# A change to a kernel

A Trainium2 kernel in Tile for eight cores. Each change is traced through the code before it is run; then its result is given, and at the end why.

## The inputs

From the reference program:

~~~python
D_MODEL = 1024
BATCH = 1
SEQ = 256
DEPTH = 2
HEAD_DIM = 64
N_HEADS = D_MODEL // HEAD_DIM
H_DSA = N_HEADS // 2
H_FOX = N_HEADS - H_DSA
D_LATENT = D_MODEL // 8
H_IDX = 8
D_IDX = 64
TOPK_MAX = 256
Q_BLOCK = 128
D_FF = ((8 * D_MODEL // 3 + 127) // 128) * 128
N_BUCKETS = 32
MAX_DISTANCE = 128
EPS = 1e-6
NEG = -1e30
kernel_name = 'hybrid_dsa_fox_macaron'
_drawn_inputs = setup_float32
def setup_float32(seed: int = 0) -> dict:
    key = jax.random.key(0)
    ks = jax.random.split(key, 20)
    in_width = H_DSA * HEAD_DIM + D_LATENT + H_IDX * D_IDX + D_IDX + H_IDX + 3 * H_FOX * HEAD_DIM + H_FOX
    f32 = jnp.float32
    def nrm(k, shape, fan_in):
        return jax.random.normal(k, shape, f32) * (fan_in ** -0.5)
    def gain(k, shape):
        return 1.0 + 0.05 * jax.random.normal(k, shape, f32)
    return {
        'x': jax.random.normal(ks[0], (BATCH, SEQ, D_MODEL), f32),
        'ffn1_norm': gain(ks[1], (DEPTH, D_MODEL)),
        'ffn1_gate': nrm(ks[2], (DEPTH, D_MODEL, D_FF), D_MODEL),
        'ffn1_up': nrm(ks[3], (DEPTH, D_MODEL, D_FF), D_MODEL),
        'ffn1_down': nrm(ks[4], (DEPTH, D_FF, D_MODEL), D_FF),
        'mix_norm': gain(ks[5], (DEPTH, D_MODEL)),
        'w_in': nrm(ks[6], (DEPTH, D_MODEL, in_width), D_MODEL),
        'b_forget': 2.0 + 3.0 * jax.random.uniform(ks[7], (DEPTH, H_FOX), f32),
        'ckv_norm': gain(ks[8], (DEPTH, D_LATENT)),
        'w_uk': nrm(ks[9], (DEPTH, D_LATENT, H_DSA, HEAD_DIM), D_LATENT),
        'w_uv': nrm(ks[10], (DEPTH, D_LATENT, H_DSA, HEAD_DIM), D_LATENT),
        'w_out': nrm(ks[11], (DEPTH, D_MODEL, D_MODEL), D_MODEL),
        'ffn2_norm': gain(ks[12], (DEPTH, D_MODEL)),
        'ffn2_gate': nrm(ks[13], (DEPTH, D_MODEL, D_FF), D_MODEL),
        'ffn2_up': nrm(ks[14], (DEPTH, D_MODEL, D_FF), D_MODEL),
        'ffn2_down': nrm(ks[15], (DEPTH, D_FF, D_MODEL), D_FF),
        'rel_bias': 0.5 * jax.random.normal(ks[16], (N_BUCKETS, H_DSA), f32),
        'final_norm': gain(ks[17], (D_MODEL,)),
    }
def setup_float32(seed=0):
    import zlib
    import numpy as np
    out = dict(_drawn_inputs(seed))
    spreads = {}
    factors = {}
    for name, (base, spread) in spreads.items():
        noise = np.random.default_rng([zlib.crc32(name.encode()), seed]).standard_normal(out[name].shape)
        drawn = base * np.exp(spread * noise) if base else spread * noise
        out[name] = __import__('jax').numpy.asarray(drawn.astype(out[name].dtype))
    for name, factor in factors.items():
        out[name] = (out[name] * factor).astype(out[name].dtype)
    return out
def setup_inputs():
    return {k: jnp.asarray(v).astype(jnp.bfloat16) for k, v in setup_float32(0).items()}
~~~

## The kernel

This version passes the check below. Lines that stand in the diff are not repeated here, as marked.

~~~python
# ... lines 1 to 3 stand in the diff
import concourse.bass as bass
from concourse import mybir
dt = mybir.dt
ALU = mybir.AluOpType
ACT = mybir.ActivationFunctionType
AX = mybir.AxisListType
BF, F32 = dt.bfloat16, dt.float32
NCORE = 8
D = 1024
S = 256
L = 2
FF = 2816
FC = FF // NCORE
KC = D // 128
EPS = 1e-6
NEG = -1e30
TAKEN = -3e38
TOPK = 64
GROUPS = [list(range(NCORE))]
def input_shard_spec():
    ax = ("core_a", "core_b", "hbm")
    return {
        "ffn1_gate": (None, None, ax),
        "ffn1_up": (None, None, ax),
        "ffn1_down": (None, ax, None),
        "ffn2_gate": (None, None, ax),
        "ffn2_up": (None, None, ax),
        "ffn2_down": (None, ax, None),
    }
def _bucket(dist):
    n = np.maximum(dist, 0)
    nf = np.maximum(n, 1).astype(np.float32)
    large = 16 + (np.log(nf / np.float32(16)) / np.float32(math.log(128 / 16)) * np.float32(16)).astype(np.int32)
    return np.where(n < 16, n, np.minimum(large, 31))
def _tables():
    bf = ml_dtypes.bfloat16
    c128 = np.zeros((128, 512), np.float32)
    c128[:, 0:128] = np.eye(128)
    c128[:, 128:256] = 1.0
    q, s = np.arange(128)[:, None], np.arange(128)[None, :]
    c128[:, 256:384] = np.where(s <= q, 0.0, NEG)
    c128[0:16, 384:512] = np.repeat(np.eye(16), 8, axis=1)
    row = np.arange(128)
    par, qr, pair = row // 64, row % 64 // 4, row % 4
    f32 = np.zeros((128, 144), np.float32)
    f32[row, qr] = 1.0
    f32[2 * pair + par, 16 + row] = 1.0
    j = np.arange(384)
    onehot = np.zeros((33, 384), np.float32)
    past = j <= 255
    onehot[_bucket(255 - j)[past], j[past]] = 1.0
    onehot[32, ~past] = NEG
    t = 128 + 16 * np.arange(8)[:, None, None] + np.arange(16)[None, :, None]
    masks = np.where(np.arange(256)[None, None, :] <= t, 0.0, NEG).astype(np.float32)
    return c128.astype(bf), f32, onehot.astype(bf), masks
def kernel(tc, ins, outs):
    nc = tc.nc
    x, out = ins["x"], outs[0]
    pe, ve, ac, po, sy = nc.tensor, nc.vector, nc.scalar, nc.gpsimd, nc.sync
    t128, tf32, tone, tmask = _tables()
    c128_d = nc.inline_tensor(t128, name="c128")
    f32_d = nc.inline_tensor(tf32, name="cf32")
    one_d = nc.inline_tensor(tone, name="conehot")
    mask_d = nc.inline_tensor(tmask, name="cmask")
    pid = sy.partition_id()
    with (
        tc.sbuf_pool(name="const", bufs=1) as cp,
        tc.sbuf_pool(name="weights", bufs=1) as wp,
        tc.sbuf_pool(name="recv", bufs=1) as rp,
        tc.sbuf_pool(name="work", bufs=2) as kp,
        tc.psum_pool(name="psum", bufs=1) as pp,
    ):
        def ctile(shape, dtype, name, pool=cp):
# ... lines 77 to 89 stand in the diff
            ac.dma_start(out=graw[i * 16 : i * 16 + 16, :], in_=ins[n].rearrange("l (c p) -> (l c) p", p=128))
        ac.dma_start(out=graw[48:56, :], in_=ins["final_norm"].rearrange("(c p) -> c p", p=128))
        gains = ctile([128, 7, KC], F32, "gains")
        f32c = ctile([128, 144], F32, "f32c")
        ac.dma_start(out=f32c[:], in_=f32_d[:, :])
        sel, headsel = f32c[:, 0:16], f32c[0:8, 16:144]
        relw = ctile([33, 31 * 8], BF, "relw")
        po.memset(relw[:], 0.0)
        po.memset(relw[32:33, 120:128], 1.0)
        ac.dma_start(out=relw[0:32, 120:128], in_=ins["rel_bias"][:, :])
        negone, posone = ctile([1, 128], F32, "negone"), ctile([1, 128], F32, "posone")
        po.memset(negone[:], -1.0)
        po.memset(posone[:], 1.0)
        epsd, epsc = ctile([128, 1], F32, "epsd"), ctile([128, 1], F32, "epsc")
        po.memset(epsd[:], D * EPS)
        po.memset(epsc[:], 128 * EPS)
        ac.preload_act_table_set("natural_log_exp_and_others")
# ... lines 107 to 116 stand in the diff
            po.memset(G[:, KC * FC:], 0.0)
            po.memset(U[:, KC * FC:], 0.0)
            for k in range(0, KC, 4):
                for t, n in ((G, "gate"), (U, "up")):
                    load(
                        1077,
                        t[:, k * FC : (k + 4) * FC].rearrange("p (c f) -> p c f", c=4),
                        ins[f"ffn{which}_{n}"][l].rearrange("(c p) f -> p c f", p=128)[:, k : k + 4, :],
                    )
            dsrc = ins[f"ffn{which}_down"][l]
            load(795, Dn[:, 0, :], dsrc[0:128])
            load(795, Dn[:, 1, :], dsrc[128:256])
# ... lines 129 to 134 stand in the diff
                W[n] = ctile([128, KC, width], BF, f"W{n}{l}", wp)
            po.memset(W["c"][:, :, 0:64], 0.0)
            for k in range(0, KC, 4):
                load(1589, W["qi"][:, k : k + 4, :], w[:, k : k + 4, 640:1152])
            load(820, W["kw"][:], w[:, :, 1152:1224])
            load(728, W["a"][:, :, 0:64], w[:, :, bass.ds(pid * 64, 64)])
            load(728, W["a"][:, :, 64:128], w[:, :, bass.ds(1224 + pid * 64, 64)])
            load(448, W["c"][:, :, 0:1], w[:, :, bass.ds(2760 + pid, 1)])
            load(728, W["c"][:, :, 64:128], w[:, :, bass.ds(1736 + pid * 64, 64)])
            load(1456, W["g"][:, :, 0:128], w[:, :, 512:640])
            load(728, W["g"][:, :, 128:192], w[:, :, bass.ds(2248 + pid * 64, 64)])
            ukr = ctile([128, 128], BF, f"ukr{l}", wp)
            po.memset(ukr[:, 64:128], 0.0)
            load(91, ukr[:, 0:64], ins["w_uk"][l].rearrange("c h d -> c (h d)")[:, bass.ds(pid * 64, 64)])
            bfg = ctile([1, 1], BF, f"bf{l}", wp)
# ... lines 150 to 155 stand in the diff
            for i in range(2):
                for k in range(0, 8, 4):
                    load(
                        1589,
                        wo[64 * i : 64 * i + 64, k : k + 4],
# ... lines 161 to 170 stand in the diff
                ve.tensor_scalar(W["gc"][:], gc[:], math.sqrt(128.0), None, ALU.mult)
# ... lines 172 to 199 stand in the diff
            shared.append(t[:])
            return t
        AG = [rbuf([128, 8, 128], f"ag{X}") for X in range(2)]
        RS = [[rbuf([128, 8, 64], f"rs{X}{b}") for b in range(2)] for X in range(2)]
        QL = [[rbuf([128, 8, 16], f"ql{l}{X}") for X in range(2)] for l in range(L)]
        OB = [[rbuf([128, 8, 16], f"or{l}{X}") for X in range(2)] for l in range(L)]
        with tc.collective(replica_groups=GROUPS, shared_outs=shared, sems=2 * (1 + 9 * L)) as cc:
            free = list(cc.sems)
            def gather(dst, src):
                sem = free.pop()
                inc = cc.remote_dma_broadcast_einops(dst, src, remote_sem=sem, repeat="R p f -> S p R f")
                cc.wait_inc(sem, inc, acquire=[dst])
            def scatter(dst, src):
# ... lines 213 to 242 stand in the diff
                    return pe.matmul(
# ... lines 244 to 407 stand in the diff
                rc, lc = wk([128, 1], F32, "rc"), wk([128, 1], F32, "lc")
# ... lines 409 to 495 stand in the diff
                        kvs[l] = {
# ... lines 497 to 541 stand in the diff
~~~

## The check

Each version is built for the chip and then run in the instruction-level simulator with its race detector on. The run must end, and the outputs must be finite and agree with the reference within bounds. A version can fail by a data race, a semaphore race, a deadlock, NaN or inf, wrong values, a read of memory that it has not written, or a refusal by the build. The simulator fills memory that was never written with NaN and refuses most reads of bytes that still belong to an earlier tile. Tile gives a tile its slot at its first write; tiles of one tag take their slots in the order in which the code first writes them, while other ready work may be reordered; a deadlock over slots is found when the kernel is built.

## Change 1, to the kernel above

~~~diff
--- before.py
+++ after.py
@@ -1,3 +1,5 @@
+import heapq
+import itertools
 import math
 import ml_dtypes
 import numpy as np
@@ -77,13 +79,22 @@
             return pool.tile(shape, dtype, name=name, tag=name)
         def wk(shape, dtype, name, bufs=2):
             return kp.tile(shape, dtype, name=name, tag=name, bufs=bufs)
-        BUFS = {"gu": 3, "dn": 2, "m": 3}
-        def bank(tag, shape, dtype=F32):
-            return pp.tile(shape, dtype, name=tag, tag=tag, bufs=BUFS[tag])
+        free_banks = list(range(8))
+        in_use = {}
+        def bank(shape, dtype=F32):
+            i = free_banks.pop(0)
+            t = pp.tile(shape, dtype, name=f"bank{i}", tag=f"bank{i}", bufs=1)
+            in_use[id(t)] = (i, t)
+            return t
+        def release(*tiles):
+            for t in tiles:
+                free_banks.append(in_use.pop(id(t))[0])
         xo = ctile([16, 2, D], BF, "xo")
         sy.dma_start(out=xo[:], in_=x[0].rearrange("(two p) d -> p two d", two=2)[bass.ds(pid * 16, 16)])
         c128 = ctile([128, 512], BF, "c128")
         sy.dma_start(out=c128[:], in_=c128_d[:, :])
+        win = ctile([33, 272], BF, "win")
+        sy.dma_start(out=win[:], in_=one_d[:, bass.ds(112 - pid * 16, 272)])
         ident, ones, maskf, selT = c128[:, 0:128], c128[:, 128:256], c128[:, 256:384], c128[0:16, 384:512]
         graw = ctile([56, 128], BF, "graw")
         for i, n in enumerate(("ffn1_norm", "mix_norm", "ffn2_norm")):
@@ -107,10 +118,12 @@
         one8 = ctile([8, 1], F32, "one8")
         po.memset(one8[:], 1.0)
         chunks = []
+        part = [None]
         def load(ns, out_, in_):
             with nc.allow_non_contiguous_dma(reason="columns of a weight"):
-                chunks.append((ns, sy.dma_start(out=out_, in_=in_)))
+                chunks.append((ns, sy.dma_start(out=out_, in_=in_), part[0]))
         def load_ffn(l, which):
+            part[0] = (l, which)
             G = ctile([128, KC * FC + 32], BF, f"G{l}{which}", wp)
             U = ctile([128, KC * FC + 32], BF, f"U{l}{which}", wp)
             Dn = ctile([128, 3, D], BF, f"D{l}{which}", wp)
@@ -129,6 +142,7 @@
             load(596, Dn[0:96, 2, :], dsrc[256:352])
             return G, U, Dn
         def load_mix(l):
+            part[0] = (l, "proj")
             W = {}
             w = ins["w_in"][l].rearrange("(c p) f -> p c f", p=128)
             for n, width in (("qi", 512), ("kw", 72), ("a", 128), ("c", 128), ("g", 192)):
@@ -150,6 +164,7 @@
             load(10, bfg[:], ins["b_forget"][l : l + 1, bass.ds(pid, 1)])
             gc = ctile([128, 128], BF, f"gc{l}", wp)
             load(182, gc[:], ins["ckv_norm"][l : l + 1, :].to_broadcast([128, 128]))
+            part[0] = (l, "out")
             W["uv"] = ctile([128, 512], BF, f"uv{l}", wp)
             load(364, W["uv"][:], ins["w_uv"][l].rearrange("c h d -> c (h d)"))
             W["wo"] = wo = ctile([128, 8, D], BF, f"wo{l}", wp)
@@ -161,10 +176,11 @@
                         ins["w_out"][l][512 * i + 64 * k : 512 * i + 64 * k + 256].rearrange("(h d) f -> d h f", h=4),
                     )
             def finish():
-                pt = bank("m", [128, 128], BF)
+                pt = bank([128, 128], BF)
                 pe.transpose(pt[:], ukr[:], ident)
                 W["uk"] = ctile([128, 128], BF, f"uk{l}", wp)
                 ve.tensor_copy(W["uk"][0:64, :], pt[0:64, :])
+                release(pt)
                 W["bf"] = ctile([1, 1], F32, f"bff{l}", wp)
                 ve.tensor_copy(W["bf"][:], bfg[:])
                 W["gc"] = ctile([128, 128], F32, f"gcf{l}", wp)
@@ -172,28 +188,33 @@
             W["finish"] = finish
             return W
         weights = {(0, 1): load_ffn(0, 1)}
-        win = ctile([33, 272], BF, "win")
-        sy.dma_start(out=win[:], in_=one_d[:, bass.ds(112 - pid * 16, 272)])
+        upfront = len(chunks)
         masks = ctile([16, 256], F32, "masks")
         sy.dma_start(out=masks[:], in_=mask_d[bass.ds(pid, 1), :, :].squeeze(0))
         weights[0, "mix"] = load_mix(0)
-        upfront = len(chunks)
         weights[0, 2] = load_ffn(0, 2)
         weights[1, 1] = load_ffn(1, 1)
         weights[1, "mix"] = load_mix(1)
         weights[1, 2] = load_ffn(1, 2)
         queue = chunks[upfront:]
         def feed(inst, ns):
+            last_event[0] = inst
             while queue and ns > 0:
-                t, d = queue.pop(0)
-                ns -= t
-                tc.add_manual_dep(
-                    d.ins, inst.ins.name, mybir.DependencyInfo(mybir.DependencyClass.Sync, mybir.DependencyReason.DATA),
-                    reason="paced load",
-                )
-        pg_ = bank("m", [128, 56], BF)
+                ns -= queue[0][0]
+                after(inst)
+        def after(inst):
+            tc.add_manual_dep(
+                queue.pop(0)[1].ins, inst.ins.name,
+                mybir.DependencyInfo(mybir.DependencyClass.Sync, mybir.DependencyReason.DATA), reason="paced load",
+            )
+        last_event = [None]
+        def require(p):
+            while any(c[2] == p for c in queue):
+                after(last_event[0])
+        pg_ = bank([128, 56], BF)
         pe.transpose(pg_[:], graw[:], ident[0:56, 0:56])
         ve.tensor_scalar(gains[:].rearrange("p n c -> p (n c)"), pg_[:], 32.0, None, ALU.mult)
+        release(pg_)
         shared = []
         def rbuf(shape, name):
             t = ctile(shape, BF, name, rp)
@@ -213,30 +234,71 @@
                 sem = free.pop()
                 inc = cc.remote_dma_broadcast_einops(dst, src, remote_sem=sem, rearrange="R p S f -> S p R f")
                 cc.wait_inc(sem, inc, acquire=[dst])
-            def norm_gather(h, gain, X, squares=None):
-                sq = squares or wk([128, KC, 16], BF, "sq")
-                done = 4 if squares else 0
+            events, count, pe_free = [], itertools.count(), [0.0]
+            def spawn(thread, t):
+                heapq.heappush(events, (t, next(count), thread))
+            def run():
+                while events:
+                    t, _, thread = heapq.heappop(events)
+                    if t - pe_free[0] > 0.45 and free_banks:
+                        keep_warm(1)
+                        pe_free[0] = max(pe_free[0], t - 0.6) + 0.26
+                    nxt = next(thread, None)
+                    if nxt is not None:
+                        spawn(thread, nxt)
+            def busy(t, d):
+                pe_free[0] = max(pe_free[0], t) + d
+            def keep_warm(n):
+                w = bank([128, 512])
+                for _ in range(n):
+                    pe.matmul(w[:], ident, c128[:], start=True, stop=True)
+                release(w)
+            def norm_gather(h, gain, X, t, then, sq=None):
+                if sq is None:
+                    sq = wk([128, KC, 16], BF, "sq")
+                    done = 0
+                else:
+                    done = 4
+                yield t + 0.1
                 ac.activation(sq[:, done:], h[:, done:], ACT.Square)
                 hg = wk([128, KC, 16], F32, "hg")
                 ve.tensor_tensor(hg[:], h[:], gains[:, gain].unsqueeze(2).to_broadcast([128, KC, 16]), ALU.mult)
-                st = bank("m", [128, 16])
+                yield t + 0.4
+                st = bank([128, 16])
+                busy(t + 0.4, 0.2)
                 for c in range(KC):
                     pe.matmul(st[:], ones, sq[:, c, :], start=(c == 0), stop=(c == KC - 1))
+                yield t + 0.8
                 lg = wk([128, 16], F32, "lg")
                 ac.activation(lg[:], st[:], ACT.Ln, bias=epsd[:])
+                release(st)
                 rstd = wk([128, 16], F32, "rstd")
                 ac.activation(rstd[:], lg[:], ACT.Exp, scale=-0.5)
+                yield t + 1.3
                 hn = wk([128, KC, 16], BF, "hn", 4)
                 ve.tensor_tensor(hn[:], hg[:], rstd[:].unsqueeze(1).to_broadcast([128, KC, 16]), ALU.mult)
                 gather(AG[X][:], hn[:].rearrange("p c t -> p (c t)"))
-                return hn
+                then(hn, t + 3.0)
             def view(X):
                 return AG[X][:].rearrange("p r (c t) -> p r c t", c=KC)
-            def ffn(h, X, W, budget, gain, by_row=False):
+            def silu(gu, act, j, t):
+                yield t
+                n = 128 if j < 2 else 96
+                e = wk([128, 128], F32, "e", 4)
+                ac.activation(e[0:n], gu[0:n, 0, :], ACT.Exp, scale=-1.0)
+                ac.activation(e[0:n], e[0:n], ACT.Ln, bias=1.0)
+                ac.activation(e[0:n], e[0:n], ACT.Exp, scale=-1.0)
+                yield t + 0.95
+                ve.tensor_tensor(e[0:n], e[0:n], gu[0:n, 0, :], ALU.mult)
+                ve.tensor_tensor(act[0:n, j, :], e[0:n], gu[0:n, 1, :], ALU.mult)
+                release(gu)
+            def ffn(h, X, W, part_, budgets, gain, t, then, by_row=False):
                 G, U, Dn = W
+                if part_ in [c[2] for c in queue]:
+                    require(part_)
                 hv = view(X)
                 act = wk([128, 3, 128], BF, "act")
-                gu = [bank("gu", [128, 2, 128]) for _ in range(3)]
+                gu = [None] * 3
                 def project(j, i, c):
                     w = (G, U)[i]
                     o = c * FC + j * 128
@@ -244,164 +306,259 @@
                         gu[j][:, i, :], w[:, o : o + 128], hv[:, :, c, :],
                         start=(i == 0 and c == 0), stop=(c == KC - 1), skip_group_check=True,
                     )
-                def sigmoid(j):
-                    n = 128 if j < 2 else 96
-                    e = wk([128, 128], F32, "e", 6)
-                    ac.activation(e[0:n], gu[j][0:n, 0, :], ACT.Exp, scale=-1.0)
-                    ac.activation(e[0:n], e[0:n], ACT.Ln, bias=1.0)
-                    ac.activation(e[0:n], e[0:n], ACT.Exp, scale=-1.0)
-                    return e
-                def times(j, e, i, out_):
-                    n = 128 if j < 2 else 96
-                    ve.tensor_tensor(out_, e[0:n], gu[j][0:n, i, :], ALU.mult)
-                e = {}
-                steps = [(0, 0), (0, 1), (1, 0), (2, 0), (1, 1), (2, 1)]
                 if by_row:
+                    yield t
+                    gu = [bank([128, 2, 128]) for _ in range(3)]
                     for c in range(KC):
-                        for j, i in steps:
-                            project(j, i, c)
-                for k, (j, i) in enumerate(steps):
-                    if k in (2, 4):
-                        yield
-                    if not by_row:
-                        for c in range(KC):
-                            m = project(j, i, c)
+                        for j in range(3):
+                            m = project(j, 0, c)
+                            project(j, 1, c)
+                            if c == 0 and j == 0:
+                                feed(m, budgets[0])
+                    busy(t, 3.2)
+                    for j in range(3):
+                        spawn(silu(gu[j], act, j, t + 3.4 + 0.75 * j), t + 3.4 + 0.75 * j)
+                    d = t + 4.45
+                else:
+                    for j in range(3):
+                        yield t + 1.05 * j
+                        gu[j] = bank([128, 2, 128])
+                        for i in range(2):
+                            for c in range(KC):
+                                m = project(j, i, c)
+                            if j == 0 and i == 0:
+                                feed(m, budgets[0])
+                        busy(t + 1.05 * j, 1.05)
+                        spawn(silu(gu[j], act, j, t + 1.05 * j + 1.3), t + 1.05 * j + 1.25)
+                    d = t + 3.15
+                pd = [None] * 2
+                for k, at in enumerate((d, d + 0.75, d + 1.5)):
+                    yield at
+                    busy(at, 0.53)
+                    n = 128 if k < 2 else 96
+                    for b in range(2):
                         if k == 0:
-                            feed(m, budget)
-                    n = 128 if j < 2 else 96
-                    if i == 0:
-                        e[j] = sigmoid(j)
-                        times(j, e[j], 0, e[j][0:n])
-                    else:
-                        times(j, e[j], 1, act[0:n, j, :])
-                yield
-                for b in range(2):
-                    pd = bank("dn", [128, 4, 128])
-                    for k in range(3):
-                        n = 128 if k < 2 else 96
+                            pd[b] = bank([128, 4, 128])
                         for i in range(4):
                             c = b * 4 + i
-                            pe.matmul(
-                                pd[:, i, :], Dn[0:n, k, c * 128 : c * 128 + 128], act[0:n, k, :],
+                            m = pe.matmul(
+                                pd[b][:, i, :], Dn[0:n, k, c * 128 : c * 128 + 128], act[0:n, k, :],
                                 start=(k == 0 and i == 0), stop=(k == 2), skip_group_check=True,
                             )
+                feed(m, budgets[1])
+                for b in range(2):
+                    yield d + 2.0 + 0.3 * b
                     dn = wk([128, 8, 4, 16], BF, "dn", 3)
                     for i, eng in ((0, ac.copy), (2, ve.tensor_copy)):
-                        eng(dn[:].rearrange("p s c t -> p c s t")[:, i : i + 2], pd[:, i : i + 2, :].rearrange("p c (s t) -> p c s t", s=8))
+                        eng(dn[:].rearrange("p s c t -> p c s t")[:, i : i + 2], pd[b][:, i : i + 2, :].rearrange("p c (s t) -> p c s t", s=8))
+                    release(pd[b])
                     scatter(RS[X][b][:], dn[:].rearrange("p s c t -> p s (c t)"))
-                yield
                 hn = wk([128, KC, 16], F32, "h", 4)
                 sq = wk([128, KC, 16], BF, "sq")
+                at = d + 3.4
                 for b in range(2):
-                    ps = bank("m", [128, 64])
+                    yield at
+                    busy(at, 0.22)
+                    ps = bank([128, 64])
                     for r in range(8):
                         m = pe.matmul(ps[:], ident, RS[X][b][:, r, :], start=(r == 0), stop=(r == 7))
                         if r == 0 and b == 1:
-                            feed(m, budget)
+                            feed(m, budgets[2])
+                    at += 0.4
+                    yield at
                     part = slice(4 * b, 4 * b + 4)
                     ve.scalar_tensor_tensor(
                         hn[:, part].rearrange("p c t -> p (c t)"), ps[:], 0.5, h[:, part].rearrange("p c t -> p (c t)"), ALU.mult, ALU.add
                     )
+                    release(ps)
                     if b == 0:
                         ac.activation(sq[:, 0:4], hn[:, 0:4], ACT.Square)
-                        yield
-                hb = norm_gather(hn, gain, X, sq)
-                yield
-                return hn, hb
-            def softmax_t(pl, n, name, copy, pauses):
+                yield from norm_gather(hn, gain, X, at + 0.2, lambda hb, t: then(hn, hb, t), sq)
+            def softmax_t(pl, n, name, copy, t, out_):
+                s = n / 256
+                yield t
                 nm = wk([128, 1], F32, name + "nm")
                 ve.tensor_reduce(nm[:], pl[:, 0:n], AX.X, ALU.max, negate=True)
+                yield t + 0.2 + 0.27 * s
                 p = wk([128, 256], BF, name + "p")
                 sm = wk([128, 1], F32, name + "sm")
                 ac.activation(p[:, 0:n], pl[:, 0:n], ACT.Exp, bias=nm[:], accum_out=sm[:])
-                if pauses:
-                    yield
+                release(pl)
+                t += 0.65 + 0.48 * s
+                yield t
                 rs = wk([128, 1], F32, name + "rs")
                 ve.reciprocal(rs[:], sm[:])
                 pn = wk([128, 256], BF, name + "pn")
                 ve.tensor_scalar(pn[:, 0:n], p[:, 0:n], rs[:], None, ALU.mult)
-                pt = bank("m", [128, 256], BF)
+                yield t + 0.5
+                busy(t + 0.5, 0.13)
+                pt = bank([128, 256], BF)
                 for k in range(n // 128):
                     pe.transpose(pt[:, k * 128 : k * 128 + 128], pn[:, k * 128 : k * 128 + 128], ident)
-                ps = wk([128, 256], BF, name + "pt")
-                copy(ps[:, 0:n], pt[:, 0:n])
-                return ps
-            def mix(h, hn, W, kv, X, l, gain):
+                yield t + 0.85
+                copy(out_[:, 0:n], pt[:, 0:n])
+                release(pt)
+            def mix(h, hn, W, kv, X, l, gain, t, then):
                 n = 128 * (X + 1)
                 cols = slice(X * 128, X * 128 + 128)
                 hv = view(X)
                 tv = lambda a: a.rearrange("p (s t) -> p s t", s=8)
-                pq4 = bank("m", [128, 16, 4])
+                O = OB[l][X]
+                top, step, end = ((t + 2.95, 0.66, t + 8.9), (t + 3.3, 0.92, t + 11.4))[X]
+                yield t - 1.35
+                require((l, "proj"))
+                busy(t - 1.35, 1.2)
+                pq4 = bank([128, 16, 4])
                 for j in range(4):
                     for c in range(KC):
                         pe.matmul(pq4[:, :, j], W["qi"][:, c, 128 * j : 128 * j + 128], hn[:, c, :], start=(j == 0 and c == 0), stop=(c == KC - 1), skip_group_check=True)
-                pw8 = bank("m", [8, 16])
+                pw8 = bank([8, 16])
                 for c in range(KC):
                     pe.matmul(pw8[:], W["kw"][:, c, 64:72], hn[:, c, :], start=(c == 0), stop=(c == KC - 1))
+                yield t - 0.2
                 qi = wk([128, 64], BF, "qi")
                 ac.copy(qi[:], pq4[:].rearrange("p t j -> p (t j)"))
+                release(pq4)
+                yield t
                 z = wk([8, 128], F32, "z")
                 ve.tensor_tensor(
                     z[:].rearrange("p (a t j) -> p a t j", a=2, t=16), headsel.rearrange("p (a t j) -> p a t j", a=2, t=16),
                     pw8[:].unsqueeze(1).unsqueeze(3).to_broadcast([8, 2, 16, 4]), ALU.mult,
                 )
-                pw = bank("m", [128, 1])
-                pe.matmul(pw[:], z[:], one8[:], start=True, stop=True)
-                wcol = wk([128, 1], F32, "wcol")
-                ac.copy(wcol[:], pw[:])
-                yield
-                pk = bank("m", [72, 128])
+                release(pw8)
+                pk = bank([72, 128])
+                busy(t, 1.06)
                 for c in range(KC):
                     m = pe.matmul(pk[:], W["kw"][:, c, :], hv[:, :, c, :], start=(c == 0), stop=(c == KC - 1))
                     if c == 0:
                         feed(m, 2200)
+                pw = bank([128, 1])
+                pe.matmul(pw[:], z[:], one8[:], start=True, stop=True)
+                pa = bank([128, 128])
+                for c in range(KC):
+                    pe.matmul(pa[:], W["a"][:, c, :], hv[:, :, c, :], start=(c == 0), stop=(c == KC - 1))
+                yield t + 0.75
+                ac.copy(kv["ki"][64:128, cols], pk[0:64, :])
                 ve.tensor_copy(kv["ki"][0:64, cols], pk[0:64, :])
-                ac.copy(kv["ki"][64:128, cols], pk[0:64, :])
-                pa = bank("gu", [128, 128])
-                for c in range(KC):
-                    pe.matmul(pa[:], W["a"][:, c, :], hv[:, :, c, :], start=(c == 0), stop=(c == KC - 1))
-                prel = bank("m", [128, 256])
+                release(pk)
+                hc = wk([128, KC, 128], BF, "hc")
+                ve.tensor_copy(hc[:].rearrange("p c (r t) -> p c r t", r=8), hv.rearrange("p r c t -> p c r t"))
+                wcol = wk([128, 1], F32, "wcol")
+                ac.copy(wcol[:], pw[:])
+                release(pw)
+                yield t + 1.1
+                busy(t + 1.1, 0.26)
+                prel = bank([128, 256])
                 for a in range(2):
                     hp = slice(64 * a, 64 * a + 64)
                     pe.matmul(prel[hp, 0:n], qi[hp, :], kv["ki"][hp, 0:n], start=True, stop=True)
+                qa = wk([128, 128], BF, "qa")
+                ac.mul(qa[:], pa[:], 0.125)
+                release(pa)
+                yield t + 1.36
+                busy(t + 1.36, 0.53)
+                pc = bank([128, 128])
+                for c in range(KC):
+                    pe.matmul(pc[:], W["c"][:, c, :], hv[:, :, c, :], start=(c == 0), stop=(c == KC - 1))
+                yield t + 1.6
                 rw = wk([128, 256], F32, "rw")
                 ve.tensor_scalar(rw[:, 0:n], prel[:, 0:n], 0.0, wcol[:], ALU.max, ALU.mult)
-                hc = wk([128, KC, 128], BF, "hc")
-                ve.tensor_copy(hc[:].rearrange("p c (r t) -> p c r t", r=8), hv.rearrange("p r c t -> p c r t"))
-                qa = wk([128, 128], BF, "qa")
-                ac.mul(qa[:], pa[:], 0.125)
-                pc = bank("gu", [128, 128])
-                for c in range(KC):
-                    pe.matmul(pc[:], W["c"][:, c, :], hv[:, :, c, :], start=(c == 0), stop=(c == KC - 1))
-                psc = bank("m", [16, 256])
+                release(prel)
+                yield t + 1.9
+                busy(t + 1.9, 0.07)
+                pl = bank([128, 128])
+                pe.matmul(pl[:], W["uk"][0:64, :], qa[0:64, :], start=True, stop=True)
+                yield t + 2.0
+                busy(t + 2.0, 0.53)
+                psc = bank([16, 256])
                 pe.matmul(psc[:, 0:n], sel, rw[:, 0:n], start=True, stop=True)
+                spawn(own_head(pc, pl, qa, hc, hv, W, kv, X, l, t), t + 2.15)
+                yield top - 0.3
                 work = wk([16, 256], F32, "work")
                 ve.tensor_tensor(work[:, 0:n], psc[:, 0:n], masks[:, 256 - n : 256], ALU.add)
-                pl = bank("gu", [128, 128])
-                pe.matmul(pl[:], W["uk"][0:64, :], qa[0:64, :], start=True, stop=True)
+                release(psc)
+                m8 = wk([16, 8], F32, "m8")
+                for r in range(TOPK // 8):
+                    yield top + step * r
+                    ve.max(m8[:], work[:, 0:n])
+                    yield top + step * (r + 0.5)
+                    m = ve.match_replace(work[:, 0:n], m8[:], work[:, 0:n], TAKEN)
+                    if r % 2:
+                        feed(m, 1000)
+                yield end
+                mb = wk([16, 256], BF, "mb")
+                ve.tensor_scalar(mb[:, 0:n], work[:, 0:n], -2e38, NEG, ALU.is_gt, ALU.mult)
+                yield end + 0.02
+                busy(end, 0.4)
+                pq = bank([128, 256])
+                pe.matmul(pq[:, 0:n], qvs[l, X][:], kv["ct"][:, 0:n], start=True, stop=False)
+                pe.matmul(pq[:, 0:n], ident, bias[:, 256 - n : 256], start=False, stop=False)
+                pe.matmul(pq[:, 0:n], selT, mb[:, 0:n], start=False, stop=True)
+                pt = wk([128, 256], BF, "dpt")
+                yield from softmax_t(pq, n, "d", ve.tensor_copy, end + 0.6, pt)
+                t = end + (2.5 if X == 0 else 2.9)
+                yield t
+                busy(t, 0.13)
+                pol = bank([128, 128])
+                for k in range(X + 1):
+                    pe.matmul(pol[:], kv["c"][:, k, :], pt[:, k * 128 : k * 128 + 128], start=(k == 0), stop=(k == X))
+                yield t + 0.3
+                ol = wk([128, 128], BF, "ol")
+                ve.tensor_copy(ol[:], pol[:])
+                release(pol)
+                yield t + 0.6
+                require((l, "out"))
+                busy(t + 0.6, 0.25)
+                po_ = bank([64, 8, 16])
+                olv = ol[:].rearrange("c (t h) -> c h t", h=8)
+                for hh in range(8):
+                    pe.matmul(po_[:, hh, :], W["uv"][:, hh * 64 : hh * 64 + 64], olv[:, hh, :], start=True, stop=True)
+                yield t + 1.0
+                ve.tensor_copy(O[0:64], po_[:])
+                release(po_)
+                yield t + 1.35
+                busy(t + 1.35, 1.75)
+                pw_ = bank([128, KC, 16])
+                for hh in range(8):
+                    for c in range(KC):
+                        pe.matmul(
+                            pw_[:, c, :], W["wo"][:, hh, c * 128 : c * 128 + 128], O[:, hh, :],
+                            start=(hh == 0 and c == 0), stop=(hh == 7), skip_group_check=True,
+                        )
+                yield t + 3.25
+                out_ = wk([128, KC, 16], F32, "h", 4)
+                ve.tensor_tensor(out_[:], pw_[:], h[:], ALU.add)
+                release(pw_)
+                yield from norm_gather(out_, gain, X, t + 3.45, lambda hb, t: then(out_, hb, t))
+            def own_head(pc, pl, qa, hc, hv, W, kv, X, l, t):
+                n = 128 * (X + 1)
+                cols = slice(X * 128, X * 128 + 128)
+                tv = lambda a: a.rearrange("p (s t) -> p s t", s=8)
+                O = OB[l][X]
+                yield t + 2.15
                 QS = wk([128, 8, 16], BF, "QS")
                 ac.copy(QS[:], tv(pl[:]))
+                release(pl)
                 scatter(QL[l][X][:], QS[:])
-                m8 = wk([16, 8], F32, "m8")
-                def top8(rounds):
-                    for r in range(rounds):
-                        ve.max(m8[:], work[:, 0:n])
-                        m = ve.match_replace(work[:, 0:n], m8[:], work[:, 0:n], TAKEN)
-                    feed(m, 1000)
-                yield
-                ac.copy(kv["fk"][64:128, cols], pc[64:128, :])
+                fm = wk([1, 128], F32, "fm")
+                ve.tensor_scalar(fm[:], pc[0:1, :], W["bf"][:], 0.0, ALU.add, ALU.min)
                 fa = wk([1, 128], F32, "fa")
                 ac.activation(fa[:], pc[0:1, :], ACT.Abs, bias=W["bf"][:])
+                ac.copy(kv["fk"][64:128, cols], pc[64:128, :])
+                release(pc)
                 fe = wk([1, 128], F32, "fe")
                 ac.activation(fe[:], fa[:], ACT.Exp, scale=-1.0)
                 fl = wk([1, 128], F32, "fl")
                 ac.activation(fl[:], fe[:], ACT.Ln, bias=1.0)
-                fm = wk([1, 128], F32, "fm")
-                ve.tensor_scalar(fm[:], pc[0:1, :], W["bf"][:], 0.0, ALU.add, ALU.min)
-                top8(1)
-                pgc = bank("dn", [128, 192])
+                yield t + 2.6
+                busy(t + 2.6, 0.8)
+                pgc = bank([128, 192])
                 for c in range(KC):
                     pe.matmul(pgc[:], hc[:, c, :], W["g"][:, c, :], start=(c == 0), stop=(c == KC - 1))
+                yield t + 3.5
+                lf = wk([1, 128], F32, "lf")
+                po.tensor_tensor(lf[:], fm[:], fl[:], ALU.subtract)
+                yield t + 3.65
                 junk = wk([128, 128], BF, "junk")
                 ss = wk([128, 1], F32, "ss")
                 ac.activation(junk[:], pgc[:, 0:128], ACT.Square, accum_out=ss[:])
@@ -409,87 +566,67 @@
                 ac.activation(lc[:], ss[:], ACT.Ln, bias=epsc[:])
                 ac.activation(rc[:], lc[:], ACT.Exp, scale=-0.5)
                 ac.copy(kv["v"][:, X, :], pgc[:, 128:192])
-                lf = wk([1, 128], F32, "lf")
-                ve.tensor_tensor(lf[:], fm[:], fl[:], ALU.subtract)
+                yield t + 4.0
                 init = 0.0 if X == 0 else kv["cum"][0:1, 127:128]
                 ve.tensor_tensor_scan(kv["cum"][0:1, cols], posone[:], lf[:], init, ALU.mult, ALU.add)
-                top8(1)
+                qv = qvs[l, X] = wk([128, 128], BF, "qv")
+                ac.copy(qv[:].rearrange("p (t r) -> p r t", r=8), QL[l][X][:])
+                yield t + 4.6
                 ve.scalar_tensor_tensor(kv["c"][:, X, :], pgc[:, 0:128], rc[:], W["gc"][:], ALU.mult, ALU.mult)
-                pct = bank("m", [128, 128], BF)
-                pe.transpose(pct[:], kv["c"][:, X, :], ident)
-                ac.copy(kv["ct"][:, cols], pct[:])
-                yield
-                pf = bank("gu", [128, 256])
+                release(pgc)
+                busy(t + 4.6, 0.75)
+                pf = bank([128, 256])
                 pe.matmul(pf[:, 0:n], qa[64:128, :], kv["fk"][64:128, 0:n], start=True, stop=False)
                 pe.matmul(pf[:, 0:n], negone[:], kv["cum"][0:1, 0:n], start=False, stop=False)
                 pe.matmul(pf[:, n - 128 : n], ident, maskf, start=False, stop=True)
-                top8(1)
-                g = softmax_t(pf, n, "f", ac.copy, True)
-                next(g)
-                top8(1)
-                yield
-                try:
-                    next(g)
-                except StopIteration as e:
-                    pt = e.value
-                top8(1)
-                pvf = bank("m", [128, 128])
+                yield t + 5.3
+                busy(t + 5.3, 0.07)
+                pct = bank([128, 128], BF)
+                pe.transpose(pct[:], kv["c"][:, X, :], ident)
+                yield t + 5.6
+                ac.copy(kv["ct"][:, cols], pct[:])
+                release(pct)
+                pt = wk([128, 256], BF, "fpt")
+                yield from softmax_t(pf, n, "f", ac.copy, t + 5.65, pt)
+                yield t + 8.0
+                busy(t + 8.0, 0.13)
+                pvf = bank([128, 128])
                 for k in range(X + 1):
                     pe.matmul(pvf[64:128, :], kv["v"][:, k, :], pt[:, k * 128 : k * 128 + 128], start=(k == 0), stop=(k == X))
+                yield t + 8.3
                 FS = wk([128, 8, 16], BF, "FS")
                 ac.copy(FS[64:128], tv(pvf[64:128, :]))
-                O = OB[l][X]
+                release(pvf)
                 scatter(O[64:128], FS[64:128])
-                top8(1)
-                yield
-                top8(1)
-                yield
-                top8(1)
-                mb = wk([16, 256], BF, "mb")
-                ve.tensor_scalar(mb[:, 0:n], work[:, 0:n], -2e38, NEG, ALU.is_gt, ALU.mult)
-                yield
-                qv = wk([128, 128], BF, "qv")
-                ac.copy(qv[:].rearrange("p (t r) -> p r t", r=8), QL[l][X][:])
-                pq = bank("m", [128, 256])
-                pe.matmul(pq[:, 0:n], qv[:], kv["ct"][:, 0:n], start=True, stop=False)
-                pe.matmul(pq[:, 0:n], ident, bias[:, 256 - n : 256], start=False, stop=False)
-                pe.matmul(pq[:, 0:n], selT, mb[:, 0:n], start=False, stop=True)
-                pt = yield from softmax_t(pq, n, "d", ve.tensor_copy, True)
-                yield
-                pol = bank("m", [128, 128])
-                for k in range(X + 1):
-                    pe.matmul(pol[:], kv["c"][:, k, :], pt[:, k * 128 : k * 128 + 128], start=(k == 0), stop=(k == X))
-                ol = wk([128, 128], BF, "ol")
-                ve.tensor_copy(ol[:], pol[:])
-                po_ = bank("m", [64, 8, 16])
-                olv = ol[:].rearrange("c (t h) -> c h t", h=8)
-                for hh in range(8):
-                    pe.matmul(po_[:, hh, :], W["uv"][:, hh * 64 : hh * 64 + 64], olv[:, hh, :], start=True, stop=True)
-                ve.tensor_copy(O[0:64], po_[:])
-                yield
-                pw_ = bank("m", [128, KC, 16])
-                for hh in range(8):
-                    for c in range(KC):
-                        pe.matmul(
-                            pw_[:, c, :], W["wo"][:, hh, c * 128 : c * 128 + 128], O[:, hh, :],
-                            start=(hh == 0 and c == 0), stop=(hh == 7), skip_group_check=True,
-                        )
-                out_ = wk([128, KC, 16], F32, "h", 4)
-                ve.tensor_tensor(out_[:], pw_[:], h[:], ALU.add)
-                yield
-                hb = norm_gather(out_, gain, X)
-                yield
-                return out_, hb
-            def chain(X):
-                pt = bank("m", [128, KC, 16], BF)
+            def finish(X, t):
+                yield t
+                fc = wk([128, KC, 128], BF, "hc")
+                ve.tensor_copy(fc[:].rearrange("p c (r t) -> p c r t", r=8), view(X).rearrange("p r c t -> p c r t"))
+                yield t + 0.45
+                busy(t + 0.45, 0.6)
+                py = bank([128, D], BF)
+                for c in range(KC):
+                    pe.transpose(py[:, c * 128 : c * 128 + 128], fc[:, c, :], ident)
+                yield t + 1.2
+                yt = wk([128, D], BF, "yt", 1)
+                ve.tensor_copy(yt[:], py[:])
+                release(py)
+                sy.dma_start(out=out[0, X * 128 : X * 128 + 128, :], in_=yt[:])
+            def start(X, t):
+                yield t
+                pt = bank([128, KC, 16], BF)
                 for c in range(KC):
                     pe.transpose(pt[:, c, :], xo[:, X, c * 128 : c * 128 + 128], ident[0:16, 0:16])
                 h = wk([128, KC, 16], F32, "h", 4)
                 ve.tensor_copy(h[:], pt[:])
-                norm_gather(h, 0, X)
-                yield
-                for l in range(L):
-                    h, hb = yield from ffn(h, X, weights[l, 1], 1500 if l else 0, 2 + l, by_row=(l == 0 and X == 0))
+                release(pt)
+                yield from norm_gather(h, 0, X, t + 0.9, lambda hb, t: stage(0, 0, X, h, hb, START + SKEW * X))
+            def stage(l, k, X, h, hb, t):
+                if l == L:
+                    spawn(finish(X, t), t)
+                    return
+                then = lambda h, hb, t: stage(l + (k == 2), (k + 1) % 3, X, h, hb, t)
+                if k == 1:
                     W = weights[l, "mix"]
                     if X == 0:
                         W["finish"]()
@@ -497,45 +634,27 @@
                             "ki": wk([128, 256], BF, "ki", 1), "fk": wk([128, 256], BF, "fk", 1), "ct": wk([128, 256], BF, "ct", 1),
                             "c": wk([128, 2, 128], BF, "ckv", 1), "v": wk([128, 2, 64], BF, "v", 1), "cum": wk([1, 256], F32, "cum", 1),
                         }
-                    h, hb = yield from mix(h, hb, W, kvs[l], X, l, 4 + l)
-                    h, hb = yield from ffn(h, X, weights[l, 2], 1500, 1 if l < L - 1 else 6)
-                fc = wk([128, KC, 128], BF, "hc")
-                ve.tensor_copy(fc[:].rearrange("p c (r t) -> p c r t", r=8), view(X).rearrange("p r c t -> p c r t"))
-                py = bank("dn", [128, D], BF)
-                for c in range(KC):
-                    pe.transpose(py[:, c * 128 : c * 128 + 128], fc[:, c, :], ident)
-                yt = wk([128, D], BF, "yt", 1)
-                ve.tensor_copy(yt[:], py[:])
-                sy.dma_start(out=out[0, X * 128 : X * 128 + 128, :], in_=yt[:])
-            def position_bias():
-                pb = bank("m", [128, 256])
+                    spawn(mix(h, hb, W, kvs[l], X, l, 4 + l, t, then), t - 1.35)
+                    return
+                budgets = (1100, 0, 1100)
+                if l == 0 and k == 0:
+                    budgets = ((3200, 800, 1500), (0, 1500, 1500))[X]
+                gain = 2 + l if k == 0 else 1 if l < L - 1 else 6
+                spawn(ffn(h, X, weights[l, 1 if k == 0 else 2], (l, 1 if k == 0 else 2), budgets, gain, t, then, by_row=(l == 0 and k == 0 and X == 0)), t)
+            def position_bias(t):
+                yield t
+                busy(t, 2.0)
+                pb = bank([128, 256])
                 for q in range(16):
                     pe.matmul(pb[:], relw[:, (15 - q) * 8 : (15 - q) * 8 + 128], win[:, 15 - q : 271 - q], start=(q == 0), stop=(q == 15))
+                yield t + 3.6
                 ve.tensor_copy(bias[:], pb[:])
+                release(pb)
             bias = ctile([128, 256], BF, "bias")
-            kvs = {}
-            f_at = (0, 1.0, 1.9, 3.2, 6.0, 6.6)
-            m_at = (
-                (-1.4, 0, 2.3, 4.2, 5.0, 6.2, 6.9, 7.6, 8.6, 9.5, 10.9, 13.0),
-                (-1.4, 0, 2.3, 4.6, 5.6, 7.3, 8.4, 9.5, 10.6, 11.5, 13.0, 15.1),
-            )
-            stage = ((9.3, 16.0), (9.3, 18.5))
-            plan = []
-            for X in range(2):
-                t = 5.0 + 4.4 * X
-                plan.append((0.1 * X, X))
-                for l in range(L):
-                    plan += [(t + a, X) for a in f_at]
-                    t += stage[X][0]
-                    plan += [(t + a, X) for a in m_at[X]]
-                    t += stage[X][1]
-                    plan += [(t + a, X) for a in f_at]
-                    t += stage[X][0]
-                plan.append((t, X))
-            plan.sort()
-            halves = [chain(0), chain(1)]
+            kvs, qvs = {}, {}
+            START, SKEW = 11.0, 5.2
             with tc.manual_schedule():
-                for i, (_, X) in enumerate(plan):
-                    next(halves[X], None)
-                    if i == 1:
-                        position_bias()
+                spawn(start(0, 4.5), 4.5)
+                spawn(start(1, 5.0), 5.0)
+                spawn(position_bias(7.0), 7.0)
+                run()
~~~

### Trace

1. Hunks in order.
- Imports of `heapq` and `itertools`.
- `bank(tag,…)` with tags gu/dn/m becomes eight tags `bank0..7`, bufs=1, with `free_banks` and `release`.
- The `win` DMA moves earlier.
- `chunks` entries gain a part name; `load_mix` marks "proj" and "out".
- `W["finish"]` and `pg_` use the new banks.
- `upfront` now precedes `load_mix(0)`, so those loads are paced; `feed` gains `after`, `last_event`, `require`.
- A heap of timed generators replaces `plan`; `keep_warm` matmuls are added.
- `norm_gather`, `ffn`, `softmax_t`, `mix` become timed threads; `silu`, `own_head`, `finish`, `start`, `stage` are new; "e" goes from 6 to 4 buffers; `lf` moves to `po`.

2. Can `free_banks.pop(0)` meet an empty list? Times follow from the code. X0's first ffn is at 11.0, by row: d=15.45, norm at 19.85, mix at 22.85. X1's ffn is at 16.2: d=19.35, norm at 23.75, mix at 26.75. Around 19.35, X1 holds gu1, gu2, pd0, pd1 and X0 holds one `ps`: 5. At 26.75 X0 holds pgc and X1 takes pk, pw, pa; pf joins at 27.45 before pk's release at 27.5: 5. Layer 1: X0 ffn at 51.25, mix at 61.8; X1 ffn at 58.05, d=61.2. At 61.2 to 61.35 there are gu1, gu2, pd0, pd1, pq4, pw8: 6. At 61.8 `release(pw8)` precedes pk, pw, pa: gu2, pd0, pd1 and three: 6. `keep_warm` tests `free_banks` and frees at once. Eight suffice.

3. Does any access come after its bank's release in code order, so that a bufs=1 slot deadlocks? `pq4` is released after the `qi` copy, `pw8` after `z`, `pk` after both `ki` copies, `pa` after `qa`, `prel` after `rw`, `psc` after `work`. `pc` goes after `fm`, `fa` and the `fk` copy; `pgc` after `kv["c"]`, its last reader; `pf` and `pq` after the Exp in `softmax_t`. `gu[j]` goes after the second multiply. Each release follows the last access, and `in_use` keeps the tile alive so `id(t)` is unique. Closed.

4. Do accumulation flags still hold? Each tile owns a bank. In `ffn` only i=0, c=0 starts; i=1, c=0 finds bits cleared and overwrites, in both loop orders. In the down projection, `pd[b]` starts at k=0, i=0 in its own bank; other i overwrite at k=0, then add. The Trainium skill's PSUM page says a first matmul clears the whole bank's bits on the quadrants it writes, with overwrite where they are clear, which fits. The largest tiles, [128,4,128] F32, [128,512] F32 and [128,1024] BF, are 2048 bytes.

5. Is `act[:, j]` written before the down matmul reads it? By row: silu writes at t+4.35+0.75j; the reader is at t+4.45+0.75j. Otherwise 2.25, 3.30, 4.35 against 3.15, 3.90, 4.65. In order for every j.

6. Can a paced load depend on an instruction emitted after its consumer? `W["finish"]()` reads `ukr`, `bfg`, `gc` when `stage` runs, before mix's `require((l, "proj"))`. For l=0 that is 19.85+1.3 = 21.15. Pops of proj (1589, 1589, 820, 728, 728, 448, 728, 1456, 728, 91, 10, 182): feed 3200 at 11.0 takes three; 0 at 16.2 takes none; 800 at 16.95 takes both `a`; 1500 at 19.25 takes both `c` and g's 1456; X1's 1500 at 20.85 takes 728, 91, 10, 182, then 364 and one wo. All are tied by 20.85, before 21.15. The margin is small but the heap order is fixed.

7. The same for l=1, finish at 60.1. At 22.85 feed 2200 takes two wo; at 23.15 the last. The 2200 at 26.75 and 1000 at 26.79 take the four gate/up chunks of (0,2); X0's remaining three top-k feeds take its three downs and two chunks of (1,1); X1's four feeds through 36.95 finish (1,1) and take the first qi. Then 40.7: second qi; 47.5: kw, a; 47.65: a, c; 51.25: c, g; 54.45: g, ukr, bfg, gc, uv. Tied by 54.45, before 60.1. Part (1,1) is tied before 51.25.

8. Other parts: `require` ties leftovers to `last_event[0]`, the last feed, always earlier than the consumer; the first feed precedes every require. "out" is required before `po_` and `pw_`, (1,2) before its gate matmuls. Dependencies along the load order are monotone.

9. Do rotating work tags wedge? "h" with 4: first writes alternate X0, X1 throughout (layer 1: X1 mix at 86.15, X0 ffn2 at 86.6), and the fifth reuses one dead since the first ffn. "e" with 4: a life is 0.95 with starts 0.75 or 1.05 apart, so at most three or four live. Mix tags occur once per (l, X), with layers 39 apart. kv tiles with bufs 1: layer 1 writes after 62, layer 0's readers are emitted by about 42.

10. Are cross-thread values ready? `qvs[l, X]` is set at t+4.0, read past t+8.9. `kv["ct"]` is written at t+5.6, `O[64:128]` scattered at t+8.3, both read later. X0's `cum` at 26.85 precedes X1's scan at 30.75.

11. Remote reuse: the next gather into AG[X] follows receipt of every peer's O scatter, which depends on pvf, v, pgc and hc; earlier AG matmuls sit before it on TensorE, where matmuls complete in program order by the Trainium skill's TensorE page. After ffn, both RS halves precede the gather. Semaphores: 2·(1+9·2)=38, popped identically on each core.

12. `po.tensor_tensor` has SBUF operands only, so GpSimd's ban from PSUM is respected. `win` and `c128` are DMA-written whole before their matmuls. SBUF does not grow.

13. No fault was found. The riskiest new access is finish's transpose of `ukr` before any require, closed by `feed(m, budgets[1])` of X1 at 20.85. The internal placement of remote DMAs is not shown. The forecast is a pass.

Verdict before the run: it passes the check (chance of passing: 83 in 100).

### Result

The version passed the check.

## Why change 1 passed

A near version read memory that it had not written, or went out of bounds:

~~~text
concourse.bass_interp.WorkerFailure: Worker process crashed during simulation: 1 (exit code 1), 2 (exit code 1), 3 (exit code 1), 4 (exit code 1), 5 (exit code 1), 6 (exit code 1), 7 (exit code 1), 8 (exit code 1)
Worker 1 raised RuntimeError: Attempt to read data for sbuf tensor act_367 (id: 78) accessed memory that's uninitialized
(The other workers' errors are in this exception's `raised`, and on stderr.)
~~~

From that version to this one:

~~~diff
--- before.py
+++ after.py
@@ -318,6 +318,6 @@
                     busy(t, 3.2)
                     for j in range(3):
-                        spawn(silu(gu[j], act, j, t + 3.4 + 0.8 * j), t + 3.4 + 0.8 * j)
-                    d = t + 3.2
+                        spawn(silu(gu[j], act, j, t + 3.4 + 0.75 * j), t + 3.4 + 0.75 * j)
+                    d = t + 4.45
                 else:
                     for j in range(3):
@@ -333,5 +333,5 @@
                     d = t + 3.15
                 pd = [None] * 2
-                for k, at in enumerate((d, d + 0.6, d + 1.5)):
+                for k, at in enumerate((d, d + 0.75, d + 1.5)):
                     yield at
                     busy(at, 0.53)
~~~

The down projection in `ffn` reads `act`, which separate `silu` threads write. Nothing in `run()` makes the reading thread wait for the writing one. `run()` pops events by time, so the numbers alone decide which instruction is issued first, and a read issued before its write has no earlier write to depend on. This rule comes from the code; the message confirms it.

In the row-wise branch `silu` starts at `t + 3.4 + 0.75 * j` and writes after `yield t + 0.95`: t+4.35, 5.10, 5.85. With `d = t + 4.45` and `(d, d + 0.75, d + 1.5)`, the reads come at t+4.45, 5.20, 5.95, each 0.1 later.

The near version had `d = t + 3.2` and `d + 0.6`. Its reads came at t+3.2, 3.8, 4.7, against writes at t+4.35, 5.15, 5.95, so all three preceded their writes. The message, an uninitialized read of `act_367`, fits that. The failing tile is likely that of the first X=0 `ffn`, the only one with `by_row`.

The other branch was sound in both versions: writes at t+2.25, 3.30, 4.35, and reads at t+3.15, 3.75 (now 3.90), 4.65.

The simulator pass does not settle behaviour on the chip (not run).

The trace in hindsight. The forecast was right. Step 5 decided it, comparing write and read times in both branches. Two figures are wrong. Step 2: "pf joins at 27.45 before pk's release at 27.5: 5". `release(pgc)` precedes pf's `bank` call, so pf, pk, pw and pa make 4; the peak of 6 stands. Step 9: "layers 39 apart" holds for X0 (61.8 − 22.85 = 38.95), but X1's are 41.85 apart (68.6 − 26.75); the conclusion stands. Three smaller statements are inexact without changing a conclusion. In step 2 the test of `free_banks` stands in `run()`, not in `keep_warm`. In step 9 a life of 0.95 with starts at least 0.75 apart leaves at most two `e` tiles live, so "three or four" is loose. The mix tag `hc` is also written once per X by `finish`, after layer 1. Step 13 ranked the `ukr` transpose, with 0.3 to spare, above `act`, with 0.1, where the near version broke. Step 11 depended partly on remote placement not printed. The result settles, for this run, the doubts about banks, paced loads and tag rotation.

To carry over. When hand-set times in an event queue replace program order, compute for each tile handed between threads the pop time of every write and every read, in each branch, and check that the write comes first.
